# A change to a kernel

A Trainium2 kernel in raw Bass. Each change is traced through the code before it is run; then its result is given, and at the end why.

## The inputs

From the reference program:

~~~python
D_MODEL = 1024
BATCH = 1
SEQ = 256
DEPTH = 2
CONV_WIDTH = D_MODEL // 2
CONV_GROUPS = 8
CONV_KERNEL = 31
N_HEADS = 8
HEAD_DIM = 64
N_KV_HEADS = 2
GQA = N_HEADS // N_KV_HEADS
ATTN_WIDTH = N_HEADS * HEAD_DIM
KV_WIDTH = N_KV_HEADS * HEAD_DIM
MIX_WIDTH = CONV_WIDTH + ATTN_WIDTH
N_BRANCH = 3
IN_WIDTH = 2 * CONV_WIDTH + ATTN_WIDTH + 6 * KV_WIDTH + N_HEADS * N_BRANCH
CMP_BLOCK = 32
CMP_STRIDE = 16
CMP_HIDDEN = 256
SEL_BLOCK = 64
SEL_TOPK = 8
WINDOW = 512
Q_BLOCK = 128
FORCE_BONUS = 1e4
NEG_INF = -1e30
D_FF = 2816
N_EXPERTS = 8
TOP_K = 2
D_FF_EXPERT = 3584
N_DENSE = (DEPTH + 1) // 2
N_MOE = DEPTH // 2
EPS = 1e-6
kernel_name = "hymba_conformer_nsa_moe_block"
_drawn_inputs = setup_inputs
def setup_inputs(seed: int = 0) -> dict:
    key = jax.random.key(seed)
    ks = jax.random.split(key, 32)
    def nrm(k, shape, scale):
        return jax.random.normal(k, shape, jnp.float32) * scale
    L, Dh = DEPTH, HEAD_DIM
    return {
        "x": nrm(ks[0], (BATCH, SEQ, D_MODEL), 1.0),
        "attn_norm_g": 1.0 + nrm(ks[1], (L, D_MODEL), 0.02),
        "w_in": nrm(ks[2], (L, D_MODEL, IN_WIDTH), D_MODEL ** -0.5),
        "conv_dw_w": nrm(ks[3], (L, CONV_KERNEL, CONV_WIDTH), CONV_KERNEL ** -0.5),
        "conv_dw_b": nrm(ks[4], (L, CONV_WIDTH), 0.02),
        "conv_ln_g": 1.0 + nrm(ks[5], (L, CONV_WIDTH), 0.02),
        "conv_ln_b": nrm(ks[6], (L, CONV_WIDTH), 0.02),
        "q_norm_g": 1.0 + nrm(ks[7], (L, Dh), 0.02),
        "k_norm_g": 1.0 + nrm(ks[8], (L, N_BRANCH, Dh), 0.02),
        "cmp_pos_k": nrm(ks[9], (L, CMP_BLOCK, Dh), 0.1),
        "cmp_pos_v": nrm(ks[10], (L, CMP_BLOCK, Dh), 0.1),
        "cmp_k_w1": nrm(ks[11], (L, CMP_BLOCK * Dh, CMP_HIDDEN), (CMP_BLOCK * Dh) ** -0.5),
        "cmp_k_b1": nrm(ks[12], (L, CMP_HIDDEN), 0.02),
        "cmp_k_w2": nrm(ks[13], (L, CMP_HIDDEN, Dh), CMP_HIDDEN ** -0.5),
        "cmp_k_b2": nrm(ks[14], (L, Dh), 0.02),
        "cmp_v_w1": nrm(ks[15], (L, CMP_BLOCK * Dh, CMP_HIDDEN), (CMP_BLOCK * Dh) ** -0.5),
        "cmp_v_b1": nrm(ks[16], (L, CMP_HIDDEN), 0.02),
        "cmp_v_w2": nrm(ks[17], (L, CMP_HIDDEN, Dh), CMP_HIDDEN ** -0.5),
        "cmp_v_b2": nrm(ks[18], (L, Dh), 0.02),
        "w_out": nrm(ks[19], (L, MIX_WIDTH, D_MODEL), MIX_WIDTH ** -0.5),
        "ffn_norm_g": 1.0 + nrm(ks[20], (L, D_MODEL), 0.02),
        "dense_w1": nrm(ks[21], (N_DENSE, D_MODEL, D_FF), D_MODEL ** -0.5),
        "dense_w3": nrm(ks[22], (N_DENSE, D_MODEL, D_FF), D_MODEL ** -0.5),
        "dense_w2": nrm(ks[23], (N_DENSE, D_FF, D_MODEL), D_FF ** -0.5),
        "router_w": nrm(ks[24], (N_MOE, D_MODEL, N_EXPERTS), D_MODEL ** -0.5),
        "moe_w1": nrm(ks[25], (N_MOE, N_EXPERTS, D_MODEL, D_FF_EXPERT), D_MODEL ** -0.5),
        "moe_w3": nrm(ks[26], (N_MOE, N_EXPERTS, D_MODEL, D_FF_EXPERT), D_MODEL ** -0.5),
        "moe_w2": nrm(ks[27], (N_MOE, N_EXPERTS, D_FF_EXPERT, D_MODEL), D_FF_EXPERT ** -0.5),
    }
def setup_inputs(seed=0):
    import zlib
    import numpy as np
    out = dict(_drawn_inputs(seed))
    spreads = {}
    factors = {'q_norm_g': 2.689,
     'k_norm_g': 4.149,
     'cmp_pos_k': 3.113,
     'cmp_k_b1': 8.0,
     'cmp_k_b2': 6.557,
     'cmp_v_b1': 2.822,
     'cmp_v_b2': 3.737}
    for name, (base, spread) in spreads.items():
        noise = np.random.default_rng([zlib.crc32(name.encode()), seed]).standard_normal(out[name].shape)
        drawn = base * np.exp(spread * noise) if base else spread * noise
        out[name] = __import__('jax').numpy.asarray(drawn.astype(out[name].dtype))
    for name, factor in factors.items():
        out[name] = (out[name] * factor).astype(out[name].dtype)
    return out
~~~

## The kernel

This version passes the check below. Parts that the changes do not touch are left out, as marked.

~~~python
from contextlib import ExitStack
import concourse.bass as bass
from concourse import mybir
P = 128
BANK = 512
ALU = mybir.AluOpType
ACT = mybir.ActivationFunctionType
F32 = mybir.dt.float32
F32R = mybir.dt.float32r
I32 = mybir.dt.int32
AX_X = mybir.AxisListType.X
NEG = -1e30
EPS = 1e-6
def hymba_trunk(nc, x, w_in, cmp_k_w1, cmp_v_w1, w_out, dense_w1, dense_w3, dense_w2,
                moe_w1, moe_w3, moe_w2, small, rows, router, out):
    S, D = x.shape
    L = w_in.shape[0]
    CONV = w_out.shape[1] // 2
    HD, KV, G = 64, 2, 4
    H = KV * G
    TAPS = 31
    CMP_BLOCK, CMP_STRIDE = 32, 16
    NCMP = (S - CMP_BLOCK) // CMP_STRIDE + 1
    CPAD = 32
    MC = CPAD + NCMP
    HID = cmp_k_w1.shape[2]
    FD = dense_w1.shape[1]
    E, FE = moe_w1.shape[0], moe_w1.shape[2]
    NT = S // P
    KD = D // P
    NH = D // BANK
    CC = CONV // P
    LP = CMP_BLOCK * HD // P
    ZA = w_in.shape[2] - 2 * CONV
    AW = H * HD
    KC0, VC0, KS0, VS0, KW0, VW0, GL0 = [AW + i * KV * HD for i in range(7)]
    PAD = TAPS - 1
    CAP = P
    PASSES = S // CAP
    FCH = FE // BANK
    FB = BANK // P
    PAIR = 2
# ... lines 43 to 49 left out
    NSM = at
    assert small.shape[2] == NSM
    SLOTS, SLOT, PIECE, RAW, SPLIT = 4, 8 * BANK, 4 * BANK, 7, 3
    DG = 2 * P
    NDG = FD // DG
# ... lines 55 to 67 left out
    piece_of = {key: n for n, key in enumerate(pieces)}
    BASE = len(pieces)
# ... lines 70 to 73 left out
    XS = len(expert_stream)
# ... lines 75 to 77 left out
    with ctx:
        def sb(name, shape, dt=F32):
            return ctx.enter_context(nc.sbuf_tensor(name, shape, dt))
        def sem(name):
            return ctx.enter_context(nc.semaphore(name))
# ... lines 83 to 91 left out
        ident = sb("ident", [P, P])
        before = sb("before", [P, P])
# ... lines 94 to 124 left out
        ARENA = 11944
        mixT = attention_phase.enter_context(nc.sbuf_tensor("mixT", [P, KD, S], F32))
        arena = attention_phase.enter_context(nc.sbuf_tensor("arena", [P, ARENA], F32))
        def carve(sizes):
            at, got = 0, []
            for n in sizes:
                got.append(arena[:, at:at + n])
                at += n
            assert at <= ARENA, at
            return got
# ... lines 135 to 146 left out
        hidT = pt_[:, 1536:1536 + 4 * CPAD * 2].rearrange("p (a n) -> p a n", a=4)
        blkT = pt_[:, 2048:2048 + 2 * LP * 2 * CPAD].rearrange("p (a l m) -> p a l m", a=2, l=LP)
        hn_flat = hn[:].rearrange("p i d -> p (i d)")
        qn = hn_flat[:, 0:NT * AW].rearrange("p (i g k d) -> p i g k d", i=NT, g=G, k=KV)
        kn = hn_flat[:, NT * AW:NT * AW + NT * 2 * P].rearrange("p (i b k d) -> p i b k d", i=NT, b=2, k=KV)
        scores = hn_flat[:, 0:2 * BANK].rearrange("p (a n) -> p a n", a=2)
        probs = hn_flat[:, 2 * BANK:4 * BANK].rearrange("p (a n) -> p a n", a=2)
        cpT = sq_[:, 0:NT * BANK].rearrange("p (i n) -> p i n", i=NT)
        attention_phase.close()
        def sb_d(name, shape, dt=F32):
            return dense_phase.enter_context(nc.sbuf_tensor(name, shape, dt))
        hT_hi, hT_lo = sb_d("hT_hi", [P, KD, S], F32R), sb_d("hT_lo", [P, KD, S], F32R)
        dact_hi, dact_lo = sb_d("dact_hi", [P, 2, S], F32R), sb_d("dact_lo", [P, 2, S], F32R)
        dsg, dact = sb_d("dsg", [P, 2, 2 * S]), sb_d("dact", [P, 2, 2 * S])
        dense_phase.close()
        def sb_e(name, shape, dt=F32):
            return expert_phase.enter_context(nc.sbuf_tensor(name, shape, dt))
        h_hi, h_lo = sb_e("h_hi", [P, NT, D], F32R), sb_e("h_lo", [P, NT, D], F32R)
        xe_hi = sb_e("xe_hi", [P, KD, PAIR * CAP], F32R)
        xe_lo = sb_e("xe_lo", [P, KD, PAIR * CAP], F32R)
        actT_hi, actT_lo = sb_e("actT_hi", [P, 2, BANK], F32R), sb_e("actT_lo", [P, 2, BANK], F32R)
        ye_hi, ye_lo = sb_e("ye_hi", [P, D], F32R), sb_e("ye_lo", [P, D], F32R)
        sel = sb_e("sel", [P, NT, PAIR * CAP], F32R)
        selT = sb_e("selT", [P, S], F32R)
        slot_weight = sb_e("slot_weight", [P, 1])
# ... lines 172 to 174 left out
        bank = [ctx.enter_context(nc.psum_tensor(f"bank{b}", [P, BANK], F32)) for b in range(8)]
# ... lines 176 to 202 left out
        wo_psum, x_ready = sem("wo_psum"), sem("x_ready")
        w_hi_ready, w_lo_ready, w_used = sem("w_hi_ready"), sem("w_lo_ready"), sem("w_used")
# ... lines 205 to 215 left out
        xe_psum, xe_ready = sem("xe_psum"), sem("xe_ready")
# ... lines 217 to 219 left out
        def slot(n):
            return ring[:, (n % SLOTS) * SLOT:(n % SLOTS + 1) * SLOT]
        def raw(t):
            return ring[:, (t % RAW) * PIECE:(t % RAW + 1) * PIECE]
# ... lines 224 to 236 left out
        def view(kind, l, c):
            _, k, n = source(kind, l, c)
            return slot(slot_of[kind, l, c])[:, 0:k * n].rearrange("p (k n) -> p k n", k=k)
        def split_views(t, k):
            return [w[t % SPLIT][:].rearrange("p (k n) -> p k n", k=k) for w in (w_hi, w_lo)]
        def last_read(key):
            kind, l, c = key
            if kind[0] == "d":
                return w_lo_ready, piece_of[key] + 1
            return {"win": (glu_psum, CC * (l + 1)) if c < 2 else (z_psum, 6 * l + 2 * (c - 1)),
                    "cmp": (hid_psum, 2 * l + c + 1),
                    "wout": (wo_psum, 2 * NT * l + NH * (NT - 1) + c + 1)}[kind]
        def wait_slot(eng, kind, l, c):
            n = slot_of[kind, l, c]
            eng.wait_ge(slot_arrived[n % SLOTS], 16 * (n // SLOTS + 1))
        def nth(j, each, n):
            if j is None:
                return n
            pair, h = j
            return pair * (PAIR * each) + (h * each + n)
        def wait_raw(eng, t, j=None):
            eng.wait_ge(piece_arrived[t % RAW], nth(j, 16 * XS // RAW, 16 * (t // RAW + 1)))
# ... lines 259 to 264 left out
        NU = len(units)
        group_last = [max(n for n, un in enumerate(units) if un[0] == gi) for gi in range(len(groups))]
        def exp_count(l, n):
            return l * sum(un[5] for un in units) + sum(un[5] for un in units[:n + 1])
        BACK = (3, 5, 6, 7)
        QB = KD // 2
        XE_BANK = (1, 3, 7, 0, 2, 1, 3, 7)
        XE_AFTER = {5: 1, 6: 2, 7: 3}
        block = ctx.enter_context(nc.Block())
        @block.sync
        def _(sp):
            for i in range(NT):
                sp.dma_start(x_sb[:, i, :], x[i * P:(i + 1) * P, :]).then_inc(x_loaded, 16)
            tenant = {}
            for key in stream:
                if key in slot_of:
                    n = slot_of[key]
                    parts, dst, arrived = (2 * (n % SLOTS), 2 * (n % SLOTS) + 1), slot(n), slot_arrived[n % SLOTS]
                else:
                    t = piece_of[key]
                    parts, dst, arrived = (t % RAW,), raw(t), piece_arrived[t % RAW]
                for before_it in dict.fromkeys(tenant[q] for q in parts if q in tenant):
                    sp.wait_ge(*last_read(before_it))
                tenant.update({q: key for q in parts})
                src, k, m = source(*key)
                sp.dma_start(dst[:, 0:k * m].rearrange("p (k n) -> p k n", k=k), src).then_inc(arrived, 16)
            def stream_expert(j, e, first):
                w1 = moe_w1[e].rearrange("(k p) n -> p k n", p=P)
                w3 = moe_w3[e].rearrange("(k p) n -> p k n", p=P)
                w2 = moe_w2[e].rearrange("(k p) n -> p k n", p=P)
                for m, (kind, c, half) in enumerate(expert_stream):
                    t = BASE + m
                    if first and m < RAW:
                        for before_it in dict.fromkeys([tenant[t % RAW]]):
                            sp.wait_ge(*last_read(before_it))
                    else:
                        sp.wait_ge(w_lo_ready, j * XS + (t - RAW + 1))
                    if kind == "e2":
                        src = w2[:, c * FB + 2 * half:c * FB + 2 * half + 2, :]
                        dst = raw(t).rearrange("p (k n) -> p k n", k=2)
                    else:
                        src = (w1 if kind == "e1" else w3)[:, 4 * half:4 * half + 4, c * BANK:(c + 1) * BANK]
                        dst = raw(t).rearrange("p (k n) -> p k n", k=4)
                    sp.dma_start(dst, src).then_inc(piece_arrived[t % RAW], 16)
            stream_expert(0, 0, True)
            with sp.Fori(1, E) as j:
                stream_expert(j, j, False)
            sp.wait_ge(trips_ready, 1)
            pairs = sp.value_load(trips_i[0:1, 0:1], min_val=E // PAIR, max_val=PASSES * E // PAIR)
            with sp.If(pairs > E // PAIR):
                with sp.Fori(E, PASSES * E) as j:
                    stream_expert(j, j - E, False)
            sp.wait_ge(trips_done, 1)
            for i in range(NT):
                sp.dma_start(out[i * P:(i + 1) * P, :], x_sb[:, i, :]).then_inc(stored, 16)
            sp.wait_ge(stored, 16 * NT)
        @block.gpsimd
        def _(pl):
            nc.gpsimd.memset(ident[:], 0.0).then_inc(const_step, 1)
            nc.gpsimd.memset(ones[:], 1.0).then_inc(const_step, 1)
            nc.gpsimd.memset(causal[:], 0.0).then_inc(const_step, 1)
            nc.gpsimd.memset(cmask[:], 1.0).then_inc(const_step, 1)
            nc.gpsimd.memset(cneg[:], 0.0).then_inc(const_step, 1)
            nc.gpsimd.memset(group_mean[:], 1.0 / HD).then_inc(const_step, 1)
            nc.gpsimd.memset(minus_half[:], -0.5).then_inc(const_step, 1)
            nc.gpsimd.memset(before[:], 1.0).then_inc(const_step, 1)
            nc.gpsimd.iota(iota_f[:], pattern=[[1, P]], base=0, channel_multiplier=0,
                           allow_small_or_imprecise_dtypes=True).then_inc(const_step, 1)
            nc.gpsimd.iota(eidx[:], pattern=[[0, NT], [1, E]], base=0, channel_multiplier=0,
                           allow_small_or_imprecise_dtypes=True).then_inc(const_step, 1)
            pl.wait_ge(const_step, 10)
            nc.gpsimd.affine_select(out=ident[:], in_=ident[:], compare_op=ALU.not_equal, fill=1.0, base=0,
                                    pattern=[[-1, P]], channel_multiplier=1).then_inc(const_ready, 1)
            nc.gpsimd.affine_select(out=causal[:, P:], in_=causal[:, P:], compare_op=ALU.is_ge, fill=NEG, base=0,
                                    pattern=[[-1, P]], channel_multiplier=1).then_inc(const_ready, 1)
            for m, fill in ((cmask, 0.0), (cneg, NEG)):
                nc.gpsimd.affine_select(out=m[:], in_=m[:], compare_op=ALU.is_ge, fill=fill,
                                        base=-(CMP_BLOCK - 1), pattern=[[P, NT], [-CMP_STRIDE, NCMP]],
                                        channel_multiplier=1).then_inc(const_ready, 1)
            nc.gpsimd.affine_select(out=before[:], in_=before[:], compare_op=ALU.is_ge, fill=0.0, base=-1,
                                    pattern=[[1, P]], channel_multiplier=-1).then_inc(const_ready, 1)
            for n, p0 in enumerate((0, HD)):
                pl.wait_ge(const_ready, 5 + n)
                blk = group_mean[p0:p0 + HD, HD - p0:2 * HD - p0]
                nc.gpsimd.memset(blk, 0.0).then_inc(const_ready, 1)
            pl.wait_ge(const_ready, 7)
            nc.gpsimd.memset(u[:, :, 0:PAD], 0.0).then_inc(pads_ready, 1)
            nc.gpsimd.memset(cp[:], 0.0).then_inc(pads_ready, 1)
            for l in range(L):
                for m in (2 * l, 2 * l + 1):
                    if m % 2 == 0:
                        for i in range(NT):
                            pl.wait_ge(ms_ready, NT * m + i + 1)
                            nc.gpsimd.tensor_tensor(rms[:, i:i + 1], ss[:, i:i + 1], minus_half[:, 0:1],
                                                    ALU.pow).then_inc(rms_ready, 1)
                        pl.wait_ge(stat_ready, l + 1)
                        nc.gpsimd.tensor_tensor(rstat[:], stat[:], minus_half[:], ALU.pow).then_inc(rstat_ready, 1)
                        pl.wait_ge(rstat_ready, l + 1)
                        pl.wait_ge(cstat_ready, l + 1)
                        nc.gpsimd.tensor_tensor(cstat[0:MC, 1:2], cstat[0:MC, 0:1], minus_half[0:MC, 0:1],
                                                ALU.pow).then_inc(rcstat_ready, 1)
                    else:
                        pl.wait_ge(rcstat_ready, l + 1)
                        pl.wait_ge(centred_ready, 2 * (l + 1))
                        nc.gpsimd.tensor_tensor(u[:, :, PAD:], y[:], y[:], ALU.mult).then_inc(squares_ready, 1)
                        pl.wait_ge(squares_ready, l + 1)
                        for i in range(NT):
                            pl.wait_ge(ms_ready, NT * m + i + 1)
                            nc.gpsimd.tensor_tensor(rms[:, i:i + 1], ss[:, i:i + 1], minus_half[:, 0:1],
                                                    ALU.pow).then_inc(rms_ready, 1)
        @block.scalar
        def _(sc):
# ... lines 377 to 379 left out
            def p_(l, name, i=0, n=1):
                return par[:, l, col[name] + i:col[name] + i + n]
            def square_sums(m):
                if m == 0:
                    sc.wait_ge(x_loaded, 16 * NT)
                for i in range(NT):
                    if m > 0:
                        sc.wait_ge(x_ready, 4 * (m - 1) + NH * (i + 1))
                    nc.scalar.activation(hn[:, i, :], x_sb[:, i, :], ACT.Square,
                                         accum_out=ss[:, i:i + 1]).then_inc(ss_ready, 1)
            def high_part(t, j=None):
                wait_raw(sc, t, j)
                if t >= SPLIT:
                    sc.wait_ge(w_used, nth(j, XS, t - SPLIT + 1))
                nc.scalar.copy(w_hi[t % SPLIT][:], raw(t)).then_inc(w_hi_ready, 1)
            for l in range(L):
                square_sums(2 * l)
# ... lines 397 to 403 left out
                for n in range(6):
                    c, i = divmod(n, NT)
                    w = min(BANK, ZA - c * BANK)
                    sc.wait_ge(z_psum, 6 * l + n + 1)
                    nc.scalar.copy(z[:, i, c * BANK:c * BANK + w], bank[2 + n][:, 0:w]).then_inc(z_ready, 1)
                sc.wait_ge(z_ready, 6 * l + 6)
                for i in range(NT):
# ... lines 411 to 418 left out
                sc.wait_ge(cmp_psum, 2 * l + 2)
                nc.scalar.copy(vc[0:MC, :], bank[6][0:MC, 0:HD]).then_inc(vc_ready, 1)
                def exponentials(n):
                    gi, kv, i, b, h0, nh = units[n]
                    keys = (i + 1) * P
                    sc.wait_ge(s_ready, NU * l + n + 1)
                    if n >= 2:
                        sc.wait_ge(pT_psum, NU * l + n - 1)
                    for h in range(nh):
                        nc.scalar.activation(probs[:, n % 2, h * keys:(h + 1) * keys],
                                             scores[:, n % 2, h * keys:(h + 1) * keys], ACT.Exp,
                                             bias=negmax[:, n % 2, h:h + 1],
                                             accum_out=psumr[:, n % 2, h:h + 1]).then_inc(exp_ready, 1)
# ... lines 432 to 436 left out
                def evacuate_cpT():
                    sc.wait_ge(cpT_psum, l + 1)
                    for i in range(NT):
                        nc.scalar.copy(cpT[0:2 * CPAD, i, :], bank[6 + i][0:2 * CPAD, :]).then_inc(cpT_ready, 1)
                def evacuate_pT(n):
                    gi, kv, i, b, h0, nh = units[n]
                    sc.wait_ge(pT_psum, NU * l + n + 1)
                    if gi >= 2:
                        sc.wait_ge(o_psum, 4 * l + gi - 1)
                    dst = probsT[:, gi % 2, b, 0:i + 1, h0 * P:(h0 + nh) * P]
                    src = bank[2 + n % 2][:].rearrange("p (k n) -> p k n", k=i + 1)
                    nc.scalar.copy(dst, src).then_inc(pT_ready, 1)
                def evacuate_o(gi):
                    kv, i = groups[gi]
                    sc.wait_ge(o_psum, 4 * l + gi + 1)
                    r = slice(kv * HD, (kv + 1) * HD)
                    nc.scalar.copy(mixT[r, CC:CC + G, i * P:(i + 1) * P],
                                   bank[4 + i][r, :].rearrange("p (g t) -> p g t", g=G)).then_inc(mix_ready, 1)
# ... lines 455 to 473 left out
                square_sums(2 * l + 1)
                if l == 0:
                    for q in range(4):
                        i, h = divmod(q, 2)
                        sc.wait_ge(hT_ready, 4 * (2 * l + 1) + q + 1)
                        nc.scalar.copy(hT_hi[:, 4 * h:4 * h + 4, i * P:(i + 1) * P],
                                       hT[:, 4 * h:4 * h + 4, i * P:(i + 1) * P]).then_inc(hTs_hi, 1)
                    high_part(piece_of["d1", 0, 0])
                    high_part(piece_of["d3", 0, 0])
                    for g in range(NDG + 1):
                        if g >= 1:
                            sc.wait_ge(dact_ready, g)
                            if g >= 2:
                                sc.wait_ge(w_used, piece_of["d2", 0, g - 2] + 1)
                            nc.scalar.copy(dact_hi[:].rearrange("p a t -> p (a t)"),
                                           dact[:, (g - 1) % 2, :]).then_inc(dact_hi_ready, 1)
                            high_part(piece_of["d2", 0, g - 1])
                        if g < NDG:
                            sc.wait_ge(w_used, piece_of["d1", 0, g] + 1)
                            if g >= 2:
                                sc.wait_ge(dact_ready, g - 1)
                            nc.scalar.activation(dsg[:, g % 2, :], bank[4 + g % 2][:], ACT.Silu).then_inc(dsg_ready, 1)
                        if g + 1 < NDG:
                            high_part(piece_of["d1", 0, g + 1])
                            high_part(piece_of["d3", 0, g + 1])
            sc.wait_ge(lse_ready, 1)
            nc.scalar.activation(rv[:, 3, :], rv[:, 2, :], ACT.Exp).then_inc(lexp_ready, 1)
            for q in range(4):
                i, h = divmod(q, 2)
                sc.wait_ge(hback_psum, q + 1)
                nc.scalar.copy(h_hi[:, i, h * BANK:(h + 1) * BANK], bank[4 + q][:]).then_inc(h_hi_ready, 1)
            def gathered(pair, q):
                sc.wait_ge(xe_psum, pair * (2 * QB) + (q + 1))
                k = 2 * (q % QB)
                nc.scalar.copy((xe_hi, xe_lo)[q // QB][:, k:k + 2, :],
                               bank[XE_BANK[q]][:].rearrange("p (k s) -> p k s", k=2)).then_inc(xe_ready, 1)
            def scaled_high(j):
                sc.wait_ge(w_used, nth(j, XS, BASE))
                sc.wait_ge(selT_ready, nth(j, 2, 2))
                for n in range(NH):
                    nc.scalar.activation(ye_hi[:, n * BANK:(n + 1) * BANK], bank[5 + n][:], ACT.Copy,
                                         scale=slot_weight[:, 0:1]).then_inc(ye_hi_ready, 1)
# ... lines 516 to 519 left out
            with sc.Fori(0, pairs) as pair:
                nc.scalar.activation(cstat[:, 1:2], ones[:, 0:1], ACT.Silu)
                for h in range(PAIR):
                    j = pair, h
                    def used(kind, c, half=1):
                        sc.wait_ge(w_used, nth(j, XS, BASE + xplace[kind, c, half] + 1))
                    def actT_high(c):
                        sc.wait_ge(actT_psum, nth(j, FCH, c + 1))
                        nc.scalar.copy(actT_hi[:, c % 2, :], bank[4][:]).then_inc(actT_hi_ready, 1)
                    done = 0
                    for c in range(FCH):
# ... lines 531 to 542 left out
                        if c == 3:
                            sc.wait_ge(selT_psum, nth(j, 1, 1))
                            nc.scalar.copy(selT[:], bank[7][:, 0:S]).then_inc(selT_ready, 1)
                            nc.scalar.copy(slot_weight[:], bank[7][:, S:S + 1]).then_inc(selT_ready, 1)
                    while done < xplace["e2", FCH - 1, 0]:
                        high_part(BASE + done, j)
# ... lines 549 to 560 left out
        def _(dv):
            steps = [0]
            def link(ins):
                steps[0] += 1
                ins.then_inc(dve_step, 1)
                dv.wait_ge(dve_step, steps[0])
            V = nc.vector
            def p_(l, name, i=0, n=1):
                return par[:, l, col[name] + i:col[name] + i + n]
            dv.wait_ge(const_ready, 7)
            dv.wait_ge(pads_ready, 2)
            def normalise(m, products=None):
                l, ffn = divmod(m, 2)
                for i in range(NT):
                    for n in range(NH if m > 0 else 0):
                        if products is not None:
                            dv.wait_ge(products, 4 * l + NH * i + n + 1)
                        add_to_x(2 * n + i, i, n).then_inc(x_ready, 1)
                    dv.wait_ge(ss_ready, NT * m + i + 1)
                    V.tensor_scalar(ss[:, i:i + 1], ss[:, i:i + 1], 1.0 / D, EPS, ALU.mult, ALU.add).then_inc(ms_ready, 1)
# ... lines 581 to 592 left out
            def add_to_x(b, i, n):
                part = x_sb[:, i, n * BANK:(n + 1) * BANK]
                return V.tensor_tensor(part, part, bank[b][:], ALU.add)
            def low_part(t, j=None):
                dv.wait_ge(w_hi_ready, nth(j, XS, t + 1))
                V.tensor_tensor(w_lo[t % SPLIT][:], raw(t), w_hi[t % SPLIT][:].bitcast(F32),
                                ALU.subtract).then_inc(w_lo_ready, 1)
            conv_n = [0]
            TAP_A, TAP_B = 20, 26
            for l in range(L):
                if l == 0:
                    normalise(0)
                def glu(c):
                    dv.wait_ge(sig_ready, CC * l + c + 1)
                    V.tensor_tensor(u[:, c, PAD:], bank[c % 2][:, 0:S], sig[:, c % 2, :], ALU.mult).then_inc(u_ready, 1)
# ... lines 608 to 677 left out
                def masked_scores(n):
                    gi, kv, i, b, h0, nh = units[n]
                    keys = (i + 1) * P
                    dv.wait_ge(s_psum, NU * l + n + 1)
                    if n >= 2:
                        dv.wait_ge(exp_ready, exp_count(l, n - 2))
                    s3 = scores[:, n % 2, :].rearrange("p (h k) -> p h k", h=nh)
                    link(V.tensor_tensor(s3, bank[n % 2][:].rearrange("p (h k) -> p h k", h=nh),
                                         causal[:, 2 * P - keys:].unsqueeze(1).to_broadcast([P, nh, keys]), ALU.add))
                    V.tensor_reduce(negmax[:, n % 2, 0:nh], s3, AX_X, ALU.max, negate=True).then_inc(s_ready, 1)
# ... lines 688 to 710 left out
                V.tensor_tensor(cflat, cflat, cmx[:].unsqueeze(2).to_broadcast([P, NT * H, NCMP]),
                                ALU.subtract).then_inc(cs_ready, 1)
                dv.wait_ge(cexp_ready, NT * (l + 1))
                for i in range(NT):
# ... lines 715 to 726 left out
                for n in range(NU):
# ... lines 728 to 738 left out
                    if n == 2:
                        for h in range(2):
                            dv.wait_ge(mean_psum, 2 * l + h + 1)
                            part = y[:, 2 * h:2 * h + 2, :]
                            V.tensor_tensor(part, part, bank[6 + h][:].rearrange("p (c t) -> p c t", c=2),
                                            ALU.subtract).then_inc(centred_ready, 1)
                    if n == 6:
                        dv.wait_ge(var_psum, 2 * l + 2)
# ... lines 747 to 755 left out
                if l == 0:
                    for q in range(4):
                        i, h = divmod(q, 2)
                        part = (slice(None), slice(4 * h, 4 * h + 4), slice(i * P, (i + 1) * P))
                        dv.wait_ge(hTs_hi, q + 1)
                        V.tensor_tensor(hT_lo[part], hT[part], hT_hi[part].bitcast(F32), ALU.subtract) \
                            .then_inc(hTs_ready, 1)
                    low_part(piece_of["d1", 0, 0])
                    low_part(piece_of["d3", 0, 0])
                    for g in range(NDG + 1):
                        if g >= 1:
                            dv.wait_ge(dact_hi_ready, g)
                            V.tensor_tensor(dact_lo[:].rearrange("p a t -> p (a t)"), dact[:, (g - 1) % 2, :],
                                            dact_hi[:].rearrange("p a t -> p (a t)").bitcast(F32), ALU.subtract) \
                                .then_inc(dact_lo_ready, 1)
                            low_part(piece_of["d2", 0, g - 1])
                        if g + 1 < NDG:
                            low_part(piece_of["d1", 0, g + 1])
                        if g < NDG:
                            dv.wait_ge(dsg_ready, g + 1)
                            dv.wait_ge(w_used, piece_of["d3", 0, g] + 1)
                            V.tensor_tensor(dact[:, g % 2, :], dsg[:, g % 2, :], bank[6 + g % 2][:],
                                            ALU.mult).then_inc(dact_ready, 1)
                        if g + 1 < NDG:
                            low_part(piece_of["d3", 0, g + 1])
                    dv.wait_ge(w_used, BASE)
                    normalise(2 * l + 2)
            def r_(a):
                return rt[:, a]
            def bc(v):
                return v.unsqueeze(2).to_broadcast([P, NT, E])
            dv.wait_ge(logit_psum, 1)
            link(V.tensor_copy(r_(0), bank[0][:, 0:NT * E].rearrange("p (i e) -> p i e", i=NT)))
            def first_max(logit, top, onehot, tmp, idx):
                link(V.tensor_reduce(top, r_(logit), AX_X, ALU.max))
                link(V.tensor_tensor(r_(tmp), r_(logit), bc(top), ALU.is_equal))
                link(V.scalar_tensor_tensor(out=r_(tmp), in0=r_(tmp), scalar=-float(E), in1=eidx[:],
                                            op0=ALU.mult, op1=ALU.add))
                link(V.tensor_reduce(idx, r_(tmp), AX_X, ALU.min))
                link(V.tensor_scalar(idx, idx, float(E), None, ALU.add))
                link(V.tensor_tensor(r_(onehot), eidx[:], bc(idx), ALU.is_equal))
            first_max(0, rv[:, 0, :], 1, 2, rv[:, 4, :])
            link(V.scalar_tensor_tensor(out=r_(3), in0=r_(1), scalar=-3e38, in1=r_(0), op0=ALU.mult, op1=ALU.add))
            first_max(3, rv[:, 1, :], 4, 2, rv[:, 5, :])
            V.tensor_tensor(rv[:, 2, :], rv[:, 1, :], rv[:, 0, :], ALU.subtract).then_inc(lse_ready, 1)
            V.tensor_tensor(r_(5), r_(1), r_(4), ALU.add).then_inc(chosen_ready, 1)
            dv.wait_ge(lexp_ready, 1)
# ... lines 803 to 822 left out
            def select(pair):
                for i in range(NT):
                    for h in range(PAIR):
                        V.tensor_scalar(sel[:, i, h * CAP:(h + 1) * CAP], iota_f[:],
                                        pos_tab[:, i, bass.ds(pair * PAIR + h, 1)], None,
                                        ALU.is_equal).then_inc(sel_ready, 1)
            select(0)
            for q in range(4):
                i, h = divmod(q, 2)
                dv.wait_ge(h_hi_ready, q + 1)
                V.tensor_tensor(h_lo[:, i, h * BANK:(h + 1) * BANK], bank[4 + q][:],
                                h_hi[:, i, h * BANK:(h + 1) * BANK].bitcast(F32), ALU.subtract).then_inc(h_split, 1)
            def scaled_low(j):
                dv.wait_ge(selT_ready, nth(j, 2, 2))
                for n in range(NH):
                    dv.wait_ge(ye_hi_ready, nth(j, NH, n + 1))
                    V.scalar_tensor_tensor(out=ye_lo[:, n * BANK:(n + 1) * BANK], in0=bank[5 + n][:],
                                           scalar=slot_weight[:, 0:1],
                                           in1=ye_hi[:, n * BANK:(n + 1) * BANK].bitcast(F32),
                                           op0=ALU.mult, op1=ALU.subtract).then_inc(ye_lo_ready, 1)
            def add_back(j):
                for q, b in enumerate(BACK):
                    i, n = divmod(q, 2)
                    dv.wait_ge(back_psum, nth(j, 4, q + 1))
                    add_to_x(b, i, n).then_inc(added, 1)
# ... lines 848 to 851 left out
            with dv.Fori(0, pairs) as pair:
                for h in range(PAIR):
                    j = pair, h
                    def used(kind, c, half=1):
                        dv.wait_ge(w_used, nth(j, XS, BASE + xplace[kind, c, half] + 1))
                    def actT_low(c):
                        dv.wait_ge(actT_hi_ready, nth(j, FCH, c + 1))
                        V.tensor_tensor(actT_lo[:, c % 2, :], bank[4][:], actT_hi[:, c % 2, :].bitcast(F32),
                                        ALU.subtract).then_inc(actT_ready, 1)
                    done = 0
                    for c in range(FCH):
# ... lines 863 to 877 left out
                        if c == 0:
                            add_back(j)
                        if c == 3 and h == PAIR - 1:
                            dv.wait_ge(selT_psum, nth(j, 1, 1))
                            select(pair + 1)
                    while done <= xplace["e2", FCH - 1, 0]:
                        low_part(BASE + done, j)
                        done += 1
                    actT_low(FCH - 1)
                    low_part(BASE + xplace["e2", FCH - 1, 1], j)
            scaled_low((pairs, 0))
            add_back((pairs, 0))
            dv.wait_ge(added, pairs * (PAIR * 4) + 5)
            V.memset(cmx[:], 0.0).then_inc(trips_done, 1)
        @block.tensor
        def _(pe):
            T = nc.tensor
            pe.wait_ge(const_ready, 7)
            def transpose_rows(m):
                for i in range(NT):
                    pe.wait_ge(hn_ready, NT * m + i + 1)
                    for h in range(2):
                        for k in range(4):
                            last = T.transpose(bank[4 + 2 * i + h][:, k * P:(k + 1) * P],
                                               hn[:, i, (4 * h + k) * P:(4 * h + k + 1) * P], ident[:])
                        last.then_inc(hT_psum, 1)
                pe.wait_ge(hT_ready, 4 * (m + 1))
            def product(dst, lhs, rhs, chunks):
                for n, k in enumerate(chunks):
                    last = T.matmul(dst, lhs(k), rhs(k), start=(n == 0), stop=(n == len(chunks) - 1))
                return last
            for l in range(L):
                transpose_rows(2 * l)
# ... lines 911 to 936 left out
                for a in range(2):
# ... lines 938 to 942 left out
                    T.matmul(bank[5 + a][0:MC, 0:HID], ones[r0:r0 + 1, 0:MC], rows_sb[r0:r0 + 1, a * HID:(a + 1) * HID],
                             start=False, stop=True).then_inc(hid_psum, 1)
                pe.wait_ge(qkn_ready, 8 * (l + 1))
                for i in range(NT):
# ... lines 947 to 955 left out
                def score(n):
                    gi, kv, i, b, h0, nh = units[n]
                    keys = (i + 1) * P
                    if n >= 2:
                        pe.wait_ge(s_ready, NU * l + n - 1)
                    r = slice(kv * HD, (kv + 1) * HD)
                    for h in range(nh):
                        last = T.matmul(bank[n % 2][:, h * keys:(h + 1) * keys], qT[r, h0 + h, i * P:(i + 1) * P],
                                        kT[r, b, 0:keys], start=True, stop=True)
                    last.then_inc(s_psum, 1)
# ... lines 966 to 976 left out
                for a in range(2):
# ... lines 978 to 980 left out
                    T.matmul(bank[5 + a][0:MC, 0:HD], ones[r0:r0 + 1, 0:MC],
                             rows_sb[r0:r0 + 1, 2 * HID + a * HD:2 * HID + (a + 1) * HD],
                             start=False, stop=True).then_inc(cmp_psum, 1)
                pe.wait_ge(kcn_ready, l + 1)
                T.transpose(bank[7][:, 0:MC], kcn[0:MC].rearrange("p e d -> p (e d)"),
                            ident[0:MC, 0:MC]).then_inc(kcT_psum, 1)
                pe.wait_ge(kcT_ready, l + 1)
                pe.wait_ge(vc_ready, l + 1)
# ... lines 989 to 996 left out
                def transpose_probs(n):
                    gi, kv, i, b, h0, nh = units[n]
                    keys = (i + 1) * P
                    pe.wait_ge(p_ready, NU * l + n + 1)
                    if n >= 2:
                        pe.wait_ge(pT_ready, NU * l + n - 1)
                    for k in range(i + 1):
                        for h in range(nh):
                            last = T.transpose(bank[2 + n % 2][:, (k * nh + h) * P:(k * nh + h + 1) * P],
                                               probs[:, n % 2, h * keys + k * P:h * keys + (k + 1) * P], ident[:])
                    last.then_inc(pT_psum, 1)
# ... lines 1008 to 1045 left out
                for i in range(NT):
                    pe.wait_ge(mix_ready, 4 * l + KV * (i + 1))
                    for n in range(NH):
                        wait_slot(pe, "wout", l, n)
                        w = view("wout", l, n)
                        for k in list(range(CC, KD)) + list(range(CC)):
                            if k == 0 and n == 0 and i == 0:
                                pe.wait_ge(conv_mix, CC * (l + 1))
                            last = T.matmul(bank[2 * n + i][:], mixT[:, k, i * P:(i + 1) * P], w[:, k, :],
                                            start=(k == CC), stop=(k == CC - 1))
                        last.then_inc(wo_psum, 1)
                transpose_rows(2 * l + 1)
                if l == 0:
                    pe.wait_ge(hTs_ready, 4)
                    def up(kind, g):
                        t = piece_of[kind, 0, g]
                        pe.wait_ge(w_lo_ready, t + 1)
                        if g >= 2:
                            pe.wait_ge(dact_ready, g - 1)
                        hi, lo = split_views(t, KD)
                        for f in range(2):
                            dst = bank[(4 if kind == "d1" else 6) + g % 2][:, f * S:(f + 1) * S]
                            c = slice(f * P, (f + 1) * P)
                            for k in range(KD):
                                T.matmul(dst, hi[:, k, c], hT_hi[:, k, :], start=(k == 0), stop=False)
                                T.matmul(dst, hi[:, k, c], hT_lo[:, k, :], start=False, stop=False)
                                last = T.matmul(dst, lo[:, k, c], hT_hi[:, k, :], start=False, stop=(k == KD - 1))
                        last.then_inc(w_used, 1)
                    def down(g):
                        t = piece_of["d2", 0, g]
                        pe.wait_ge(w_lo_ready, t + 1)
                        pe.wait_ge(dact_lo_ready, g + 1)
                        hi, lo = split_views(t, 2)
                        for f in range(2):
                            first, end = g == 0 and f == 0, g == NDG - 1 and f == 1
                            for n in range(NH):
                                c = slice(n * BANK, (n + 1) * BANK)
                                for i in range(NT):
                                    dst, r = bank[2 * n + i][:], slice(i * P, (i + 1) * P)
                                    T.matmul(dst, dact_hi[:, f, r], hi[:, f, c], start=first, stop=False)
                                    T.matmul(dst, dact_hi[:, f, r], lo[:, f, c], start=False, stop=False)
                                    last = T.matmul(dst, dact_lo[:, f, r], hi[:, f, c], start=False, stop=end)
                        last.then_inc(w_used, 1)
                    for g in range(NDG):
                        up("d1", g)
                        up("d3", g)
                        if g >= 1:
                            down(g - 1)
                    down(NDG - 1)
            for i in range(NT):
                last = product(bank[0][:, i * E:(i + 1) * E], lambda k: hT[:, k, i * P:(i + 1) * P],
                               lambda k: router_sb[:, k, :], range(KD))
            last.then_inc(logit_psum, 1)
            for i in range(NT):
                for h in range(2):
                    for k in range(4):
                        last = T.transpose(bank[4 + 2 * i + h][:, k * P:(k + 1) * P],
                                           hT[:, 4 * h + k, i * P:(i + 1) * P], ident[:])
                    last.then_inc(hback_psum, 1)
            pe.wait_ge(chosen_ready, 1)
            chosen = rt[:, 5]
            T.matmul(bank[1][:, 0:E], before[:], chosen[:, 0, :], start=True, stop=True)
            T.matmul(bank[1][:, E:2 * E], ones[:], chosen[:, 0, :], start=True, stop=False)
            T.matmul(bank[1][:, E:2 * E], before[:], chosen[:, 1, :], start=False, stop=True)
            T.matmul(bank[1][:, 2 * E:3 * E], ones[:], chosen[:, 0, :], start=True, stop=False)
            T.matmul(bank[1][:, 2 * E:3 * E], ones[:], chosen[:, 1, :], start=False, stop=True).then_inc(pos_psum, 1)
            def gather(q):
                src, b = (h_hi, h_lo)[q // QB], XE_BANK[q]
                for k in range(2):
                    kk = 2 * (q % QB) + k
                    for i in range(NT):
                        last = T.matmul(bank[b][:, k * S:(k + 1) * S], src[:, i, kk * P:(kk + 1) * P],
                                        sel[:, i, :], start=(i == 0), stop=(i == NT - 1))
                last.then_inc(xe_psum, 1)
            pe.wait_ge(sel_ready, NT * PAIR)
            pe.wait_ge(h_split, 4)
            for q in range(2 * QB):
                if q in XE_AFTER:
                    pe.wait_ge(xe_ready, XE_AFTER[q])
                gather(q)
            def scatter(j):
                pe.wait_ge(selT_ready, nth(j, 2, 2))
                pe.wait_ge(ye_lo_ready, nth(j, NH, NH))
                for q, b in enumerate(BACK):
                    i, n = divmod(q, 2)
                    r, c = slice(i * P, (i + 1) * P), slice(n * BANK, (n + 1) * BANK)
                    T.matmul(bank[b][:], selT[:, r], ye_hi[:, c], start=True, stop=False)
                    T.matmul(bank[b][:], selT[:, r], ye_lo[:, c], start=False, stop=True).then_inc(back_psum, 1)
            pe.wait_ge(trips_ready, 1)
            pairs = pe.value_load(trips_i[0:1, 0:1], min_val=E // PAIR, max_val=PASSES * E // PAIR)
            with pe.Fori(0, pairs) as pair:
                for h in range(PAIR):
                    j = pair, h
                    own = slice(h * CAP, (h + 1) * CAP)
                    def split_piece(kind, c, half, k):
                        t = BASE + xplace[kind, c, half]
                        pe.wait_ge(w_lo_ready, nth(j, XS, t + 1))
                        return split_views(t, k)
                    def up(kind, c):
                        dst = bank[(0 if kind == "e1" else 2) + c % 2][:]
                        if kind == "e1" and c >= 2:
                            pe.wait_ge(act_ready, nth(j, FCH, c - 1))
                        for half in range(2):
                            hi, lo = split_piece(kind, c, half, 4)
                            for k in range(4):
                                kk = 4 * half + k
                                T.matmul(dst, xe_hi[:, kk, own], hi[:, k, :], start=(kk == 0), stop=False)
                                T.matmul(dst, xe_hi[:, kk, own], lo[:, k, :], start=False, stop=False)
                                last = T.matmul(dst, xe_lo[:, kk, own], hi[:, k, :], start=False, stop=(kk == KD - 1))
                            last.then_inc(w_used, 1)
                    def transposes(c):
                        pe.wait_ge(act_ready, nth(j, FCH, c + 1))
                        if c >= 1:
                            pe.wait_ge(actT_ready, nth(j, FCH, c))
                        for k in range(FB):
                            last = T.transpose(bank[4][:, k * P:(k + 1) * P], act[:, c % 2, k * P:(k + 1) * P],
                                               ident[:])
                        last.then_inc(actT_psum, 1)
                    def down(c, half):
                        pe.wait_ge(actT_ready, nth(j, FCH, c + 1))
                        hi, lo = split_piece("e2", c, half, 2)
                        for k in range(2):
                            f = slice((2 * half + k) * P, (2 * half + k + 1) * P)
                            first, end = c == 0 and half == 0 and k == 0, c == FCH - 1 and half == 1 and k == 1
                            for n in range(NH):
                                dst, r = bank[5 + n][:], slice(n * BANK, (n + 1) * BANK)
                                T.matmul(dst, actT_hi[:, c % 2, f], hi[:, k, r], start=first, stop=False)
                                T.matmul(dst, actT_hi[:, c % 2, f], lo[:, k, r], start=False, stop=False)
                                last = T.matmul(dst, actT_lo[:, c % 2, f], hi[:, k, r], start=False, stop=end)
                        last.then_inc(w_used, 1)
                    if h == 0:
                        pe.wait_ge(xe_ready, pair * (2 * QB) + 2 * QB)
# ... lines 1178 to 1217 left out
def kernel(**inputs):
# ... lines 1219 to 1223 left out
    B, S, D = a["x"].shape
    L, P = a["w_in"].shape[0], 128
    HD, KV, G = 64, 2, 4
    def cols(v):
        return v.reshape(L, -1, P).transpose(0, 2, 1)
    def both(v):
        return np.concatenate([v, v], axis=2).transpose(0, 2, 1)
    def positions(v):
        return v.reshape(L, -1, 2, HD).transpose(0, 2, 3, 1).reshape(L, P, -1)
    def second(v):
        return v.reshape(L, -1, P, HD).transpose(0, 2, 1, 3).reshape(L, P, -1)
# ... lines 1235 to 1253 left out
    for name, v in args:
        v = np.ascontiguousarray(v)
        arrays["in_" + name] = v
        aps.append(nc.dram_tensor("in_" + name, v.shape, mb.dt.from_np(v.dtype), kind="ExternalInput").ap())
    out = nc.dram_tensor("out_0", (S, D), mb.dt.float32, kind="ExternalOutput").ap()
# ... lines 1259 to 1262 left out
~~~

## The check

Each version is built for the chip and then run in the instruction-level simulator with its race detector on. The run must end, and the outputs must be finite and agree with the reference within bounds. A version can fail by a data race, a semaphore race, a deadlock, NaN or inf, wrong values, a read of memory that it has not written, or a refusal by the build. The simulator fills memory that was never written with NaN and refuses most reads of bytes that still belong to an earlier tile.

## Change 1, to the kernel above

~~~diff
--- before.py
+++ after.py
@@ -156,7 +156,7 @@
         def sb_d(name, shape, dt=F32):
             return dense_phase.enter_context(nc.sbuf_tensor(name, shape, dt))
         hT_hi, hT_lo = sb_d("hT_hi", [P, KD, S], F32R), sb_d("hT_lo", [P, KD, S], F32R)
-        dact_hi, dact_lo = sb_d("dact_hi", [P, 2, S], F32R), sb_d("dact_lo", [P, 2, S], F32R)
+        dact_hi, dact_lo = sb_d("dact_hi", [P, 2, 2, S], F32R), sb_d("dact_lo", [P, 2, 2, S], F32R)
         dsg, dact = sb_d("dsg", [P, 2, 2 * S]), sb_d("dact", [P, 2, 2 * S])
         dense_phase.close()
         def sb_e(name, shape, dt=F32):
@@ -483,9 +483,9 @@
                     for g in range(NDG + 1):
                         if g >= 1:
                             sc.wait_ge(dact_ready, g)
-                            if g >= 2:
-                                sc.wait_ge(w_used, piece_of["d2", 0, g - 2] + 1)
-                            nc.scalar.copy(dact_hi[:].rearrange("p a t -> p (a t)"),
+                            if g >= 3:
+                                sc.wait_ge(w_used, piece_of["d2", 0, g - 3] + 1)
+                            nc.scalar.copy(dact_hi[:, (g - 1) % 2].rearrange("p a t -> p (a t)"),
                                            dact[:, (g - 1) % 2, :]).then_inc(dact_hi_ready, 1)
                             high_part(piece_of["d2", 0, g - 1])
                         if g < NDG:
@@ -765,8 +765,10 @@
                     for g in range(NDG + 1):
                         if g >= 1:
                             dv.wait_ge(dact_hi_ready, g)
-                            V.tensor_tensor(dact_lo[:].rearrange("p a t -> p (a t)"), dact[:, (g - 1) % 2, :],
-                                            dact_hi[:].rearrange("p a t -> p (a t)").bitcast(F32), ALU.subtract) \
+                            V.tensor_tensor(dact_lo[:, (g - 1) % 2].rearrange("p a t -> p (a t)"),
+                                            dact[:, (g - 1) % 2, :],
+                                            dact_hi[:, (g - 1) % 2].rearrange("p a t -> p (a t)").bitcast(F32),
+                                            ALU.subtract) \
                                 .then_inc(dact_lo_ready, 1)
                             low_part(piece_of["d2", 0, g - 1])
                         if g + 1 < NDG:
@@ -893,8 +895,14 @@
         def _(pe):
             T = nc.tensor
             pe.wait_ge(const_ready, 7)
+            def keep_busy(b, n):
+                for _ in range(n):
+                    T.transpose(bank[b][:, 0:P], ident[:], ident[:])
             def transpose_rows(m):
                 for i in range(NT):
+                    if m > 0 and i == 1:
+                        pe.wait_ge(x_ready, 4 * (m - 1) + 1)
+                        keep_busy(0, 24)
                     pe.wait_ge(hn_ready, NT * m + i + 1)
                     for h in range(2):
                         for k in range(4):
@@ -1056,6 +1064,7 @@
                         last.then_inc(wo_psum, 1)
                 transpose_rows(2 * l + 1)
                 if l == 0:
+                    keep_busy(0, 50)
                     pe.wait_ge(hTs_ready, 4)
                     def up(kind, g):
                         t = piece_of[kind, 0, g]
@@ -1082,9 +1091,9 @@
                                 c = slice(n * BANK, (n + 1) * BANK)
                                 for i in range(NT):
                                     dst, r = bank[2 * n + i][:], slice(i * P, (i + 1) * P)
-                                    T.matmul(dst, dact_hi[:, f, r], hi[:, f, c], start=first, stop=False)
-                                    T.matmul(dst, dact_hi[:, f, r], lo[:, f, c], start=False, stop=False)
-                                    last = T.matmul(dst, dact_lo[:, f, r], hi[:, f, c], start=False, stop=end)
+                                    T.matmul(dst, dact_hi[:, g % 2, f, r], hi[:, f, c], start=first, stop=False)
+                                    T.matmul(dst, dact_hi[:, g % 2, f, r], lo[:, f, c], start=False, stop=False)
+                                    last = T.matmul(dst, dact_lo[:, g % 2, f, r], hi[:, f, c], start=False, stop=end)
                         last.then_inc(w_used, 1)
                     for g in range(NDG):
                         up("d1", g)
@@ -1117,6 +1126,7 @@
                         last = T.matmul(bank[b][:, k * S:(k + 1) * S], src[:, i, kk * P:(kk + 1) * P],
                                         sel[:, i, :], start=(i == 0), stop=(i == NT - 1))
                 last.then_inc(xe_psum, 1)
+            keep_busy(2, 36)
             pe.wait_ge(sel_ready, NT * PAIR)
             pe.wait_ge(h_split, 4)
             for q in range(2 * QB):
@@ -1131,6 +1141,7 @@
                     r, c = slice(i * P, (i + 1) * P), slice(n * BANK, (n + 1) * BANK)
                     T.matmul(bank[b][:], selT[:, r], ye_hi[:, c], start=True, stop=False)
                     T.matmul(bank[b][:], selT[:, r], ye_lo[:, c], start=False, stop=True).then_inc(back_psum, 1)
+            keep_busy(2, 30)
             pe.wait_ge(trips_ready, 1)
             pairs = pe.value_load(trips_i[0:1, 0:1], min_val=E // PAIR, max_val=PASSES * E // PAIR)
             with pe.Fori(0, pairs) as pair:
~~~

### Trace

1. Hunks in the diff's order.
   - `dact_hi`, `dact_lo` go from `[P, 2, S]` to `[P, 2, 2, S]`, a slot pair in the dense-phase region.
   - Scalar: the copy writes slot `(g - 1) % 2`; its wait on `w_used` moves from `d2, g-2` at `g >= 2` to `d2, g-3` at `g >= 3`.
   - Vector: `dact_lo` is written, and `dact_hi` read, at slot `(g - 1) % 2`.
   - Tensor: new `keep_busy(b, n)` writes `bank[b][:, 0:P]` with transposes of `ident`, raising no semaphore.
   - `transpose_rows`: for `m > 0` at `i == 1`, a wait on `x_ready >= 4*(m-1)+1`, then 24 transposes into bank 0.
   - After `transpose_rows(1)`: 50 transposes into bank 0.
   - `down(g)`: operands read at slot `g % 2`.
   - Before the `sel_ready` wait: 36 transposes into bank 2.
   - After the gather loop, before `trips_ready`: 30 transposes into bank 2.

2. Space. With S = 256, each of the two tensors grows from 2048 to 4096 bytes per partition, so the dense phase becomes 8192 + 8192 + 4096 + 4096 + 4096 + 4096 = 32768 bytes. The attention phase that shares the region holds at least `mixT` (8192) and `arena` (47776). The dense phase stays below it, so the peak does not move.

3. Shifted addresses: is a new overlap unsafe? `dsg` and `dact` move up by 4096 bytes and now reach 32768. Under the expert layout as listed, `xe_hi` covers 16384–24576 and `xe_lo` 24576–32768. They are written after `xe_psum`, which follows the gathers, `h_split`, and the whole second layer on the tensor queue. On the attention side, the writers of the shifted dense buffers run after `transpose_rows(1)` consumed `hn`, itself after the output product. Some arena tenants are carved in left-out lines, so that side is read only so far; nothing printed opens it.

4. Dense slots, NDG = 11. Which read could a reused slot overtake?
   - g = 1: scalar writes slot 0 for group 0, with no earlier tenant. g = 2: slot 1, group 1, also fresh.
   - g = 3: slot 0, group 2. The scalar engine waits for `w_used` at `piece_of["d2", 0, 0] + 1`, the end of `down(0)`, which read slot 0.
   - g = 7: slot 0, group 6, waits for `down(4)`, slot 0. g = 11: slot 0, group 10, waits for `down(8)`, slot 0.
   - The vector engine's write of `dact_lo` waits on `dact_hi_ready >= g`, raised after that same wait, so it also follows the old `down`.
   - The vector read of `dact_hi` for group g-3 precedes `dact_lo_ready`, which `down(g-3)` waited for.
   `down(g)` reads `g % 2`, and the writers at loop index g+1 use `(g+1-1) % 2`. The slots match. The wait is weaker than before, so no new cycle arises here.

5. `dact_hi[:, slot].rearrange("p a t -> p (a t)")` is `[P, 2, S]` flattened to 512 columns, equal to `dact[:, slot, :]`. The matmul operand `dact_hi[:, g % 2, f, r]` is `[P, 128]`. The shapes are legal.

6. Is the transpose in `keep_busy` legal? `ident` is fp32 `[P, P]`, the output is fp32 in PSUM, and `pe.wait_ge(const_ready, 7)` precedes all uses. The output is 512 bytes, inside one bank. Its clearing of `has_written` covers the bank (the Trainium skill's PSUM page), so a group open in that bank would lose its partial sum; each site must be checked for open groups and unread results.

7. Bank 0 in `transpose_rows`. `add_to_x(2 * n + i, i, n)` reads bank 0 at i = 0, n = 0, the first of four increments for each m. For m = 1 the wait is `x_ready >= 1`, for m = 2 it is 5, for m = 3 it is 9: in each case exactly the increment attached to the read of bank 0. No group is open there, since the projection or the `down` chain ended before that addition. Can the wait hang? The addition depends only on `wo_psum` or `w_used`, already raised by earlier tensor instructions. This site closes.

8. Bank 0, 50 transposes: the read of bank 0 was already waited for in step 7 with m = 1. The next writer is `down(0)` with `start=first` true, on the same queue, and matmuls complete in program order there. It closes.

9. Bank 2, 36 transposes before `sel_ready`. The last tenant is the layer-1 output product for i = 0, n = 1, read by `add_to_x(2, 0, 1)`, the increment taking `x_ready` to 10. `square_sums(3)` waits `4 * 2 + NH * 1` = 10 for i = 0 and then raises `ss_ready`; the vector engine waits on that before finishing the row, and the tensor queue waited on `hn_ready` for it. `hn_ready` is raised in left-out lines, but the scaled rows cannot exist before the sum. The router logits use bank 0 and the positions bank 1. This site closes.

10. Bank 2, 30 transposes after the gathers: what is in bank 2 at that moment? `XE_BANK = (1, 3, 7, 0, 2, 1, 3, 7)` and `QB = KD // 2` = 4, so the loop runs q = 0..7.
   - q = 4: `gather(4)` writes `h_lo` chunks 0 and 1 into bank 2, columns 0:512, raising `xe_psum` to 5.
   - q = 5 waits `xe_ready >= 1`, q = 6 waits 2, q = 7 waits 3.
   - Then `keep_busy(2, 30)` overwrites bank 2, columns 0:128.
   The reader is `gathered(pair, 4)`: scalar waits `xe_psum >= 5`, then copies `bank[XE_BANK[4]]` = bank 2 into `xe_lo[:, 0:2, :]`, the fifth `xe_ready`.

11. Does any wait place that copy before the transposes? The strongest wait of the tensor queue before them is `xe_ready >= 3`, which covers q = 0, 1, 2 (banks 1, 3, 7). The copies for q = 3 and q = 4 are not covered. `def scatter` executes nothing here. `pe.wait_ge(trips_ready, 1)` comes after the transposes. The wait for `2 * QB` = 8 copies sits inside the loop, at `if h == 0`, later still. The scalar wait `xe_psum >= 5` orders the copy after the gather but not before the overwrite. The suspicion stands.

12. Effect: the scalar read and the tensor write of bank 2 touch the same bytes with no order, in the same bank and quadrants. The PSUM page calls simultaneous access by two engines a collision. If the overwrite wins, `xe_lo` for chunk 0 takes identity values in its first 128 slots, which would also disturb values; but the missing order is present on every schedule.

13. Weighing: the dense double slot and three of the four filler sites are ordered by printed lines. The last filler writes bank 2 while the fifth gather's result still awaits its copy. The forecast is a data race on PSUM bank 2, met before any comparison of outputs.

Verdict before the run: it fails with a data race (chance of passing: 4 in 100).

### Result

The version failed with a data race.

~~~text
PsumBankConflict: PSUM bank conflict (core 0): Activation READ(bank2) and the earlier PE WRITE(bank2) both use PSUM bank 2, partitions 0-31, and nothing orders them: the earlier instruction is PE instruction #2284 and engine Activation is only synchronized with PE instructions through #2265.
Prior Instruction I-6383 :  PE Matmult out=[dt.float32@bank2_set:[[512, 128], [1, 128]]] in=[dt.float32@ident_set:[[128, 128], [1, 128]], dt.float32@ident_set:[[128, 128], [1, 128]]] start_tensor_calc=True stop_tensor_calc=True is_transpose=True tile_size=(128, 128) tile_position=(0, 0) 
Current Instruction I-1373 : ACT TensorCopy wait:S[xe_psum]>=5 out=[dt.float32r@xe_lo_set:[[2048, 128], [1, 512]]] in=[dt.float32@bank2_set:[[512, 128], [1, 512]]]  update:S[xe_ready]++1
Prior Instruction Traceback:
  File
~~~

## Trying a fix

Steps 10 and 11 found this: the message's PE write is from `keep_busy(2, 30)`, and its Activation read, waiting `xe_psum` >= 5, is the copy into `xe_lo`. Bank 4 is already drained by `h_split` >= 4; banks 5 and 6 are read early by `scaled_high`.

~~~diff
--- before.py
+++ after.py
@@ -1142,5 +1142,5 @@
                     T.matmul(bank[b][:], selT[:, r], ye_hi[:, c], start=True, stop=False)
                     T.matmul(bank[b][:], selT[:, r], ye_lo[:, c], start=False, stop=True).then_inc(back_psum, 1)
-            keep_busy(2, 30)
+            keep_busy(4, 30)
             pe.wait_ge(trips_ready, 1)
             pairs = pe.value_load(trips_i[0:1, 0:1], min_val=E // PAIR, max_val=PASSES * E // PAIR)
~~~

Both readers of bank 4's transposed `hT` precede `h_split` >= 4, which the tensor queue has waited for. No gather uses bank 4, and the next printed writer, `transposes(0)`, follows on the same queue, with its reader behind `actT_psum`. No semaphore count or allocation changes. What remains is a left-out reader of bank 4, or an attention tenant over the moved dense buffers that the first fault hid; both seem unlikely. Chance of passing: 90 in 100.

The patched version passed the check.

The passing run confirms that filler writes in bank 4 meet no unordered access in the simulator; the patched version was not run on a chip, and no run tested the other hunks alone. The patch cures the fault and gives up nothing of the change. By the printed code, waiting for `xe_ready` >= 5 before the filler in bank 2 would also order the two; that was not run. "banks 5 and 6 are read early by `scaled_high`" guesses at left-out call sites.

## Why change 1 failed

The rule, from the code and the message: a PSUM bank and quadrant may be rewritten only after a wait covers its last reader on another engine. Before the change, the next printed bank 2 writer was `up("e3", 0)`, behind the loop's `h == 0` wait for all the copies.

The result on a chip could be wrong too (not run): the Trainium skill's PSUM page says that two engines on one bank and quadrant at the same time raise an error, and that a colliding reader mostly gets wrong data.

The trace in hindsight. Steps 10 and 11 decided it, and both hold.

Step 7 is false in "the addition depends only on `wo_psum` or `w_used`": the Vector queue also places it behind earlier waits, for m = 2 behind `dv.wait_ge(dact_hi_ready, g)` and `dv.wait_ge(dsg_ready, g + 1)`. The passing run shows no hang in the simulator.

Step 3's attention side and step 9's `hn_ready` rested on left-out lines. Step 13 therefore says too much in "are ordered by printed lines": the lines that raise `hn_ready` are left out, and so is the order of the pieces, on which the dense slots' waits on `w_used` depend. The patched version keeps the doubled `dact_hi`/`dact_lo` slots and the other three filler sites, and the simulator's check found no fault in them together. The identity values named in step 12 were not observed, since the race ended the run first.

To carry over. When filler PE transposes are added to a PSUM bank, find the bank's last reader on another engine and the PE wait before the filler that covers that reader's completion; a wait that comes after the filler does not protect it.
